# A change to a kernel

A Trainium2 kernel in Tile. Each change is traced through the code before it is run; then its result is given, and at the end why.

## The inputs

From the reference program:

~~~python
D_MODEL = 1024
BATCH = 1
SEQ = 256
DEPTH = 2
CHUNK = 64
MEM_LEN = 256
QBLOCK = 128
EPS = 1e-6
DIFF_HEADS = 4
DIFF_DK = 64
DIFF_DV = 2 * DIFF_DK
DIFF_SCALE = DIFF_DK ** -0.5
MLA_HEADS = 4
MLA_NOPE = 128
MLA_ROPE = 64
MLA_DV = 128
MLA_Q_LORA = 256
MLA_KV_LORA = 128
MLA_SCALE = (MLA_NOPE + MLA_ROPE) ** -0.5
ROPE_BASE = 10000.0
EVEN_SPLITS = (DIFF_HEADS * 2 * DIFF_DK, DIFF_HEADS * 2 * DIFF_DK, DIFF_HEADS * DIFF_DV, MLA_Q_LORA, MLA_KV_LORA, MLA_ROPE)
EVEN_IN = sum(EVEN_SPLITS)
EVEN_MIX = DIFF_HEADS * DIFF_DV + MLA_HEADS * MLA_DV
SB_HEADS = 16
SB_DH = 64
SB_WIDTH = SB_HEADS * SB_DH
SB_SCALE = SB_DH ** -0.5
XA_HEADS = 4
XA_DH = D_MODEL // XA_HEADS
D_FF = 4 * D_MODEL
N_EVEN = (DEPTH + 1) // 2
N_ODD = DEPTH // 2
kernel_name = 'chunk_causal_hybrid_diff_mla_stickbreak'
_drawn_inputs = setup_inputs
def setup_inputs(seed: int = 0) -> dict:
    key = jax.random.key(seed)
    ks = iter(jax.random.split(key, 40))
    def nrm(shape, scale):
        return jax.random.normal(next(ks), shape, jnp.float32) * scale
    def gain(shape):
        return 1.0 + nrm(shape, 0.02)
    L, E, O, D = DEPTH, N_EVEN, N_ODD, D_MODEL
    return {
        'x': nrm((BATCH, SEQ, D), 1.0),
        'mem': nrm((BATCH, MEM_LEN, D), 1.0),
        'ev_norm': gain((E, D)),
        'ev_w_in': nrm((E, D, EVEN_IN), D ** -0.5),
        'diff_lq1': nrm((E, DIFF_DK), 0.1),
        'diff_lk1': nrm((E, DIFF_DK), 0.1),
        'diff_lq2': nrm((E, DIFF_DK), 0.1),
        'diff_lk2': nrm((E, DIFF_DK), 0.1),
        'diff_subln': gain((E, DIFF_DV)),
        'mla_g_cq': gain((E, MLA_Q_LORA)),
        'mla_w_uq': nrm((E, MLA_Q_LORA, MLA_HEADS * (MLA_NOPE + MLA_ROPE)), MLA_Q_LORA ** -0.5),
        'mla_g_ckv': gain((E, MLA_KV_LORA)),
        'mla_w_ukv': nrm((E, MLA_KV_LORA, MLA_HEADS * (MLA_NOPE + MLA_DV)), MLA_KV_LORA ** -0.5),
        'ev_w_out': nrm((E, EVEN_MIX, D), EVEN_MIX ** -0.5),
        'od_norm': gain((O, D)),
        'sb_w_in': nrm((O, D, 3 * SB_WIDTH), D ** -0.5),
        'sb_w_out': nrm((O, SB_WIDTH, D), SB_WIDTH ** -0.5),
        'xa_norm': gain((L, D)),
        'xa_mem_norm': gain((L, D)),
        'xa_wq': nrm((L, D, D), D ** -0.5),
        'xa_wkv': nrm((L, D, 2 * D), D ** -0.5),
        'xa_wo': nrm((L, D, D), D ** -0.5),
        'mlp_norm': gain((L, D)),
        'mlp_w1': nrm((L, D, D_FF), D ** -0.5),
        'mlp_w2': nrm((L, D_FF, D), D_FF ** -0.5),
        'final_norm': gain((D,)),
    }
def setup_inputs(seed=0):
    import zlib
    import numpy as np
    out = dict(_drawn_inputs(seed))
    spreads = {}
    factors = {'ev_norm': 2.723,
     'diff_lk1': 3.028,
     'diff_lq2': 3.193,
     'diff_subln': 4.658,
     'mla_g_cq': 8.0,
     'mla_g_ckv': 8.0,
     'od_norm': 6.231,
     'xa_norm': 8.0,
     'xa_mem_norm': 8.0,
     'final_norm': 2.793}
    for name, (base, spread) in spreads.items():
        noise = np.random.default_rng([zlib.crc32(name.encode()), seed]).standard_normal(out[name].shape)
        drawn = base * np.exp(spread * noise) if base else spread * noise
        out[name] = __import__('jax').numpy.asarray(drawn.astype(out[name].dtype))
    for name, factor in factors.items():
        out[name] = (out[name] * factor).astype(out[name].dtype)
    return out
~~~

## The kernel

This version passes the check below. Parts that the changes do not touch are left out, as marked.

~~~python
from contextlib import ExitStack
import numpy as np
import concourse.bass as bass
import concourse.tile as tile
from concourse import mybir
from concourse._compat import with_exitstack
F32 = mybir.dt.float32
F32R = mybir.dt.float32r
AF = mybir.ActivationFunctionType
ALU = mybir.AluOpType
AX = mybir.AxisListType
P = 128
T = 256
D = 1024
KT = D // P
EPS = 1e-6
NEG = -1.0e30
LAMBDA_INIT = 0.8 - 0.6
MLA_SCALE = 192.0 ** -0.5
C_ID, C_PERM, C_ONE = 0, 128, 256
C_COS, C_SIN = 384, 640
C_ALIBI = 896
C_MLA = 1920
C_SB = 2176
C_SCAN = 2304
C_END = 2688
G_EV, G_XA, G_MLP, G_OD, G_FIN, G_MEM = 0, (8, 32), (16, 40), 24, 48, (56, 64)
G_SUB, G_CQ, G_CKV = 72, 73, 75
G_END = 76
class Split:
    def __init__(self, kb):
        self.hi = kb.act.tile([P, KT, T], F32R, name="act_hi", tag="act")
        self.lo = kb.act.tile([P, KT, T], F32R, name="act_lo", tag="act")
class Norm(Split):
    def __init__(self, kb, gain, sums=True):
        super().__init__(kb)
        self.kb, self.gain, self.sums, self.acc = kb, gain, sums, None
    def part(self, src, kt):
        nc = self.kb.nc
        g = self.kb.gains[:, self.gain + kt:self.gain + kt + 1]
        nc.scalar.activation(out=self.hi[:, kt, :], in_=src, func=AF.Copy, scale=g)
        nc.vector.scalar_tensor_tensor(out=self.lo[:, kt, :], in0=src, scalar=g,
                                       in1=self.hi[:, kt, :].bitcast(F32),
                                       op0=ALU.mult, op1=ALU.subtract)
        if self.sums:
            self.square(src)
    def square(self, src):
        kb = self.kb
        nc = kb.nc
        sq = kb.t1("sq")
        nc.scalar.activation(out=sq, in_=src, func=AF.Square)
        if self.acc is None:
            self.acc = sq
        else:
            nc.gpsimd.tensor_tensor(out=self.acc, in0=self.acc, in1=sq, op=ALU.add)
    def finish(self, nat=True, out=None):
        return self.kb.rsqrt_mean([self.acc], D, nat=nat, out=out)
class Builder:
    def __init__(self, ctx, tc, aps, out):
        self.tc, self.nc, self.aps, self.out = tc, tc.nc, aps, out
        pool = lambda name, bufs, **kw: ctx.enter_context(tc.tile_pool(name=name, bufs=bufs, **kw))
        self.const = pool("const", 1)
        self.raw = pool("raw", 4)
        self.whp = pool("whp", 4)
        self.wlp = pool("wlp", 4)
        self.act = pool("act", 10)
        self.k1 = pool("k1", 6)
        self.k2 = pool("k2", 10)
        self.k4 = pool("k4", 6)
        self.rt = pool("rt", 3)
        self.tiny = pool("tiny", 16)
        self.psum = pool("psum", 1, space=bass.MemoryType.PSUM)
        self.banks = dict(mm=3, sc=2, tr=1, po=1, sm=1)
    def t1(self, name):
        return self.k1.tile([P, T], F32, name=name, tag="k1")
    def t2(self, name, dt=F32):
        return self.k2.tile([P, 2, T], dt, name=name, tag="k2")
    def tn(self, name):
        return self.tiny.tile([P, 8], F32, name=name, tag="tiny")
    def ps(self, tag):
        return self.psum.tile([P, 512], F32, name="ps_" + tag, tag=tag, bufs=self.banks[tag])
    def ps2(self, tag):
        return self.ps(tag).rearrange("p (a b) -> p a b", a=2)
    def unit(self, name, i, width=1024):
        return self.unit_split(self.unit_load(name, i, width), 2)
    def unit_load(self, name, i, width=1024, parts=1):
        raw = self.raw.tile([P, 1024], F32, name="raw", tag="raw")[:, :width]
        w = width // parts
        for c in range(0, width, w):
            self.nc.sync.dma_start(out=raw[:, c:c + w], in_=self.aps[name][i][:, c:c + w])
        return raw
    def unit_split(self, raw, parts=1):
        nc = self.nc
        width = raw.shape[-1]
        wh = self.whp.tile([P, 1024], F32R, name="wh", tag="wh")[:, :width]
        wl = self.wlp.tile([P, 1024], F32R, name="wl", tag="wl")[:, :width]
        w = width // parts
        for c in range(0, width, w):
            s = slice(c, c + w)
            nc.scalar.copy(out=wh[:, s], in_=raw[:, s])
            nc.vector.tensor_tensor(out=wl[:, s], in0=raw[:, s], in1=wh[:, s].bitcast(F32),
                                    op=ALU.subtract)
        return wh, wl
    def passes(self, out, pairs, start=True, stop=True, pin=False, **kw):
        n = len(pairs)
        def mm(*args, **kws):
            ins = self.nc.tensor.matmul(*args, **kws)
            if pin:
                self.tc.keep_in_program_order(ins)
        for i, ((lh, ll), (rh, rl)) in enumerate(pairs):
            mm(out, lhsT=lh, rhs=rh, start=start and i == 0, stop=False, **kw)
            mm(out, lhsT=lh, rhs=rl, start=False, stop=False, **kw)
            mm(out, lhsT=ll, rhs=rh, start=False, stop=stop and i == n - 1, **kw)
    def split_into(self, hi, lo, src):
        self.nc.scalar.copy(out=hi, in_=src)
        self.nc.vector.tensor_tensor(out=lo, in0=src, in1=hi.bitcast(F32), op=ALU.subtract)
    def split2(self, name, src):
        hl = self.k4.tile([P, 4, T], F32R, name=name, tag="k4")
        self.split_into(hl[:, 0:2, :], hl[:, 2:4, :], src)
        return hl[:, 0:2, :], hl[:, 2:4, :]
    def rsqrt_mean(self, accs, n, w=T, nat=True, out=None):
        ps = self.ps("sm")
        for i, a in enumerate(accs):
            self.nc.tensor.matmul(ps[:, 0:w], lhsT=self.ones, rhs=a, start=i == 0,
                                  stop=i == len(accs) - 1)
        return self.rsqrt_of(ps, n, w, nat, out)
    def rsqrt_of(self, ps, n, w=T, nat=False, out=None):
        nc = self.nc
        if out is not None:
            r = out
        elif w == T:
            r = self.rt.tile([P, 258], F32, name="r", tag="rt")
        else:
            r = self.k2.tile([P, 512], F32, name="r", tag="k2")
        ms = self.k2.tile([P, 512], F32, name="ms", tag="k2")[:, :w]
        y = self.k2.tile([P, 512], F32, name="y", tag="k2")[:, :w]
        nc.scalar.activation(out=y, in_=ps[:, 0:w], func=AF.Ln, scale=1.0 / n, bias=self.eps)
        nc.vector.tensor_scalar(out=ms, in0=ps[:, 0:w], scalar1=1.0 / n, scalar2=EPS,
                                op0=ALU.mult, op1=ALU.add)
        nc.scalar.activation(out=y, in_=y, func=AF.Exp, scale=-0.5)
        nc.vector.tensor_tensor(out=ms, in0=ms, in1=y, op=ALU.mult)
        nc.vector.scalar_tensor_tensor(out=ms, in0=ms, scalar=-0.5, in1=y, op0=ALU.mult, op1=ALU.mult)
        nc.vector.scalar_tensor_tensor(out=r[:, 0:w], in0=ms, scalar=1.5, in1=y, op0=ALU.add,
                                       op1=ALU.mult)
        if nat:
            pt = self.ps("sm")
            for tt in range(2):
                nc.tensor.transpose(out=pt[:, tt * P:(tt + 1) * P], in_=r[:, tt * P:(tt + 1) * P],
                                    identity=self.ident)
            nc.vector.tensor_copy(out=r[:, T:T + 2], in_=pt[:, 0:T:P])
        return r
    def bc2(self, r):
        return r[:, None, 0:T].broadcast_to([P, 2, T])
    def proj_t(self, units, n, ps, i):
        wh, wl = units
        self.passes(ps[:, i, :], [((wh[:, kt * P:(kt + 1) * P], wl[:, kt * P:(kt + 1) * P]),
                                   (n.hi[:, kt, :], n.lo[:, kt, :])) for kt in range(KT)])
    def proj_pair(self, name, i, n):
        ps = self.ps2("mm")
        for k in range(2):
            self.proj_t(self.unit(name, i + k), n, ps, k)
        return ps
    def proj_nat(self, name, i, n):
        ps = self.ps2("mm")
        halves = [self.unit(name, i), self.unit(name, i + 1)]
        for tt in range(2):
            pairs = []
            for kt in range(KT):
                wh, wl = halves[kt // 4]
                s = slice((kt % 4) * T, (kt % 4 + 1) * T)
                ts = slice(tt * P, (tt + 1) * P)
                pairs.append(((n.hi[:, kt, ts], n.lo[:, kt, ts]), (wh[:, s], wl[:, s])))
            self.passes(ps[:, tt, :], pairs)
        return ps
    def evac_nat(self, dst, ps, r):
        for tt in range(2):
            self.nc.scalar.activation(out=dst[:, tt, :], in_=ps[:, tt, :], func=AF.Copy,
                                      scale=r[:, T + tt:T + tt + 1])
    def out_proj(self, name, o, nxt):
        for nt in range(KT):
            u = self.unit(name, nt)
            ps = self.ps2("mm")
            self.proj_t(u, o, ps, 0)
            h = self.hT[:, nt, :]
            self.nc.vector.tensor_tensor(out=h, in0=ps[:, 0, :], in1=h, op=ALU.add)
            nxt.part(h, nt)
    def mem_start(self, l):
        raws = []
        for i in range(2):
            m = self.raw.tile([P, 1024], F32, name="raw", tag="raw")
            self.nc.sync.dma_start(out=m, in_=self.aps["memT"][i])
            raws.append(m)
        n = self.mem_norm[l] = Norm(self, G_MEM[l], sums=l == 0)
        for kt in range(KT):
            n.part(raws[kt // 4][:, (kt % 4) * T:(kt % 4 + 1) * T], kt)
        if l == 0:
            self.rm = self.const.tile([P, 258], F32, name="rm")
            n.finish(out=self.rm)
        self.kT[l] = self.act.tile([P, KT, T], F32, name="kT", tag="act")
        self.vN[l] = self.act.tile([P, 2, D], F32, name="vN", tag="act")
        self.kv_todo[l] = list(range(8))
    def fill(self, l, count):
        nc = self.nc
        for _ in range(count):
            if not self.kv_todo[l]:
                return
            i = self.kv_todo[l].pop(0)
            n = self.mem_norm[l]
            if i < 4:
                ps = self.proj_pair("xkv%d" % l, 2 * i, n)
                nc.vector.tensor_tensor(out=self.kT[l][:, 2 * i:2 * i + 2, :], in0=ps,
                                        in1=self.bc2(self.rm), op=ALU.mult)
            else:
                ps = self.proj_nat("xkv%d" % l, 2 * i, n)
                c = (i - 4) * T
                self.evac_nat(self.vN[l][:, :, c:c + T], ps, self.rm)
    def transposes(self, p2):
        nc = self.nc
        pT = self.k4.tile([P, 2, 384], F32, name="pT", tag="k4")
        for hh in range(2):
            ps = self.ps("tr")
            for b in range(3):
                nc.tensor.transpose(out=ps[:, b * P:(b + 1) * P], in_=p2[:, hh, b * P:(b + 1) * P],
                                    identity=self.ident)
            nc.scalar.copy(out=pT[:, hh, :], in_=ps[:, 0:384])
        return pT
    def pv(self, out, pT, v0, v1):
        nc = self.nc
        nc.tensor.matmul(out, lhsT=v0, rhs=pT[:, 0:T], start=True, stop=False)
        nc.tensor.matmul(out[:, P:T], lhsT=v1, rhs=pT[:, T:384], start=False, stop=True)
    def softmax_rows(self, ps, tabs, scale, normalise):
        nc = self.nc
        lg = self.k4.tile([P, 2, 384], F32, name="lg", tag="k4")
# ... lines 234 to 250 left out
        if normalise:
            for hh in range(2):
                for tt, (a, b) in enumerate(seg):
                    c = 2 * hh + tt
                    nc.vector.tensor_scalar(out=lg[:, hh, a:b], in0=lg[:, hh, a:b],
                                            scalar1=inv[:, c:c + 1], scalar2=None, op0=ALU.mult)
        return lg, inv
    def scores(self, parts):
        ps = self.ps("sc")
        n = len(parts)
        for tt, (a, b, s) in enumerate(((0, 128, 128), (128, 384, 256))):
            for i, (q, k) in enumerate(parts):
                self.nc.tensor.matmul(ps[:, a:b], lhsT=q[:, tt * P:(tt + 1) * P], rhs=k[:, 0:s],
                                      start=i == 0, stop=i == n - 1)
        return ps
    def rope(self, dst, x, w):
        nc = self.nc
        ps = self.ps2("sm")
        nc.tensor.matmul(ps[:, 0:w, :], lhsT=self.perm, rhs=x[:, 0:w, :], start=True, stop=True)
        z = self.t2("rope_z")
        cos = self.cos[:, None, :].broadcast_to([P, w, T])
        sin = self.sin[:, None, :].broadcast_to([P, w, T])
        nc.vector.tensor_tensor(out=z[:, 0:w, :], in0=ps[:, 0:w, :], in1=sin, op=ALU.mult)
        nc.vector.tensor_tensor(out=x[:, 0:w, :], in0=x[:, 0:w, :], in1=cos, op=ALU.mult)
        for rows in dst:
            rs = slice(*rows[0])
            nc.vector.tensor_tensor(out=rows[1], in0=x[rs, 0:w, :], in1=z[rs, 0:w, :], op=ALU.add)
    def mixer0(self, n, nxt, first):
# ... lines 279 to 287 left out
        nc.vector.tensor_tensor(out=ckr, in0=ps_kv, in1=self.bc2(r), op=ALU.mult)
        def latent(x, w, gain):
            hi, lo = self.t2("lat_hi", F32R), self.t2("lat_lo", F32R)
            sq = self.t2("lat_sq")
            nc.scalar.activation(out=sq[:, 0:w, :], in_=x[:, 0:w, :], func=AF.Square)
            for i in range(w):
                g = self.gains[:, gain + i:gain + i + 1]
                nc.scalar.activation(out=hi[:, i, :], in_=x[:, i, :], func=AF.Copy, scale=g)
                nc.vector.scalar_tensor_tensor(out=lo[:, i, :], in0=x[:, i, :], scalar=g,
                                               in1=hi[:, i, :].bitcast(F32),
                                               op0=ALU.mult, op1=ALU.subtract)
            return hi, lo, self.rsqrt_mean([sq[:, i, :] for i in range(w)], P * w, nat=w == 1)
        ch, cl, r_ckv = latent(ckr, 1, G_CKV)
        qh, ql, r_cq = latent(cq, 2, G_CQ)
        def diff_proj(pr):
            ps = self.proj_nat("w_in0", 4 + 6 * pr, n)
            av = self.t2("av")
            self.evac_nat(av, ps, r)
            ps = self.proj_pair("w_in0", 6 + 6 * pr, n)
            q = self.t2("dq")
            nc.vector.scalar_tensor_tensor(out=q, in0=ps, scalar=0.125, in1=self.bc2(r),
                                           op0=ALU.mult, op1=ALU.mult)
            ps = self.proj_pair("w_in0", 8 + 6 * pr, n)
            k = self.t2("dk")
            nc.vector.tensor_tensor(out=k, in0=ps, in1=self.bc2(r), op=ALU.mult)
            return q, k, av
# ... lines 314 to 316 left out
        qk = self.act.tile([P, KT, T], F32, name="mla_qk", tag="act")
        qn, kn = qk[:, 0:4, :], qk[:, 4:8, :]
        qv = self.act.tile([P, KT, T], F32, name="mla_qv", tag="act")
# ... lines 320 to 327 left out
        for tt in range(2):
            ps = self.ps("mm")
# ... lines 330 to 345 left out
        ps = self.ps2("mm")
# ... lines 347 to 362 left out
        def mla_pair(pr):
            ps = [self.scores([(qn[:, h, :], kn[:, h, :]), (qr[:, h, :], kr)])
                  for h in (2 * pr, 2 * pr + 1)]
            p2, _ = self.softmax_rows(ps, (self.mla_mask, self.mla_mask), MLA_SCALE, True)
            pT = self.transposes(p2)
            po = self.ps2("po")
            for hh in range(2):
                c = slice((2 * pr + hh) * P, (2 * pr + hh + 1) * P)
                self.pv(po[:, hh, :], pT[:, hh, :], vb[:, 0, c], vb[:, 1, c])
            k = 4 + 2 * pr
            self.split_into(oh[:, k:k + 2, :], ol[:, k:k + 2, :], po)
        def diff_pair(pr, q, k, av):
            pd = self.k4.tile([P, 2, 384], F32, name="pd", tag="k4")
            for hd in range(2):
                h = 2 * pr + hd
                ps = [self.scores([(q[rs, hd, :], k[rs, hd, :])])
                      for rs in (slice(0, 64), slice(64, 128))]
                tab = self.alibi[:, h * T:(h + 1) * T]
                e, inv = self.softmax_rows(ps, (tab, tab), 1.0, False)
                c2 = self.tn("c2")
                nc.vector.tensor_scalar(out=c2[:, 0:2], in0=inv[:, 2:4], scalar1=self.neglam,
# ... lines 384 to 390 left out
            pT = self.transposes(pd)
            po = self.ps2("po")
            for hd in range(2):
                c = slice(hd * P, (hd + 1) * P)
                self.pv(po[:, hd, :], pT[:, hd, :], av[:, 0, c], av[:, 1, c])
            o = self.t2("do")
            nc.scalar.copy(out=o, in_=po)
            sq = self.t2("dsq")
            nc.scalar.activation(out=sq, in_=po, func=AF.Square)
            rs = self.rsqrt_mean([sq.rearrange("p a b -> p (a b)")], P, w=512, nat=False)
            nc.vector.scalar_tensor_tensor(out=o, in0=o, scalar=self.gsub,
                                           in1=rs.rearrange("p (a b) -> p a b", a=2),
                                           op0=ALU.mult, op1=ALU.mult)
            self.split_into(oh[:, 2 * pr:2 * pr + 2, :], ol[:, 2 * pr:2 * pr + 2, :], o)
        diff_pair(0, *d0)
        mla_pair(0)
        diff_pair(1, *d1)
        mla_pair(1)
        self.fill(0, 8)
        self.out_proj("w_out0", o_all, nxt)
    def mixer1(self, n, nxt):
        nc = self.nc
        o = Split(self)
        r = None
        for g in range(4):
            if r is None:
                r = n.finish()
            ps = self.proj_pair("w_in1", 6 * g, n)
            q = self.t2("sq_q")
            nc.vector.tensor_tensor(out=q, in0=ps, in1=self.bc2(r), op=ALU.mult)
            ps = self.proj_pair("w_in1", 6 * g + 2, n)
            k = self.t2("sq_k")
            nc.vector.tensor_tensor(out=k, in0=ps, in1=self.bc2(r), op=ALU.mult)
            ps = self.proj_nat("w_in1", 6 * g + 4, n)
            v = self.t2("sq_v")
            self.evac_nat(v, ps, r)
            for pp in range(2):
                ps = [self.ps("sc") for _ in range(2)]
                for tt, (a, b, s) in enumerate(((0, 128, 128), (128, 384, 256))):
                    for hh in range(2):
                        rs = slice(64 * hh, 64 * hh + 64)
                        nc.tensor.matmul(ps[hh][:, a:b], lhsT=q[rs, pp, tt * P:(tt + 1) * P],
                                         rhs=k[rs, pp, 0:s], start=True, stop=True)
                beta = self.k4.tile([P, 2, 384], F32, name="beta", tag="k4")
                keep = self.k4.tile([P, 2, 384], F32, name="keep", tag="k4")
                sfx = self.k4.tile([P, 2, 384], F32, name="sfx", tag="k4")
                for hh in range(2):
                    z, bt, kp, c = ps[hh][:, 0:384], beta[:, hh, :], keep[:, hh, :], sfx[:, hh, :]
                    diag = z.rearrange("p (b c) -> p b c", b=3)[:, 0::2, :]
                    nc.vector.tensor_tensor(out=diag, in0=diag, op=ALU.add,
                                            in1=self.sb_mask[:, None, :].broadcast_to([P, 2, P]))
                    nc.scalar.activation(out=kp, in_=z, func=AF.Sigmoid, scale=-0.125)
                    nc.scalar.activation(out=bt, in_=z, func=AF.Sigmoid, scale=0.125)
                    nc.vector.tensor_tensor_scan(out=c[:, ::-1], data0=kp[:, ::-1], data1=self.scan1,
                                                 initial=1.0, op0=ALU.mult, op1=ALU.add)
                    for a, b in ((0, 127), (128, 383)):
                        nc.vector.tensor_tensor(out=bt[:, a:b], in0=bt[:, a:b], in1=c[:, a + 1:b + 1],
                                                op=ALU.mult)
                        nc.gpsimd.memset(bt[:, b:b + 1], 0.0)
                pT = self.transposes(beta)
                po = self.ps("po")[:, 0:T]
                for blk, (a, b, t0) in enumerate(((0, 256, 0), (256, 384, 128))):
                    for hh in range(2):
                        rs = slice(64 * hh, 64 * hh + 64)
                        cs = slice((2 * pp + hh) * 64, (2 * pp + hh) * 64 + 64)
                        nc.tensor.matmul(po[rs, t0:T], lhsT=v[:, blk, cs], rhs=pT[:, hh, a:b],
                                         start=blk == 0, stop=blk == 1)
                kt = 2 * g + pp
                self.split_into(o.hi[:, kt, :], o.lo[:, kt, :], po)
        self.tc.keep_in_program_order(
            nc.scalar.preload_act_table_set("natural_log_exp_and_others"))
        self.fill(1, 2)
        self.out_proj("w_out1", o, nxt)
    def cross(self, l, n, nxt, fills):
        nc = self.nc
        o = Split(self)
        kT, vN = self.kT[l], self.vN[l]
        sc = self.tn("sc")
        r = n.finish()
        nc.vector.tensor_scalar(out=sc[:, 0:2], in0=r[:, T:T + 2], scalar1=1.0 / 16.0, scalar2=None,
                                op0=ALU.mult)
        for h in range(4):
            hs = slice(2 * h, 2 * h + 2)
            kh, kl = self.t2("xkh", F32R), self.t2("xkl", F32R)
            self.split_into(kh, kl, kT[:, hs, :])
            pq = self.proj_pair("wq%d" % l, 2 * h, n)
            qh, ql = self.t2("xqh", F32R), self.t2("xql", F32R)
            self.split_into(qh, ql, pq)
            z = self.ps2("sc")
            for tt in range(2):
                ts = slice(tt * P, (tt + 1) * P)
                self.passes(z[:, tt, :], [((qh[:, i, ts], ql[:, i, ts]), (kh[:, i, :], kl[:, i, :]))
                                          for i in range(2)])
            self.fill(1, fills[h])
            vh, vl = self.split2("xv", vN[:, :, h * T:(h + 1) * T])
            nm, sums, inv = self.tn("nm"), self.tn("sums"), self.tn("inv")
            nc.vector.tensor_reduce(out=nm[:, 0:2], in_=z, axis=AX.X, op=ALU.max, negate=True)
            nc.vector.tensor_tensor(out=nm[:, 0:2], in0=nm[:, 0:2], in1=sc[:, 0:2], op=ALU.mult)
            e = self.t2("xe")
            for tt in range(2):
                nc.scalar.activation(out=e[:, tt, :], in_=z[:, tt, :], func=AF.Exp,
                                     bias=nm[:, tt:tt + 1], scale=sc[:, tt:tt + 1],
                                     accum_out=sums[:, tt:tt + 1])
            nc.vector.reciprocal(out=inv[:, 0:2], in_=sums[:, 0:2])
            for tt in range(2):
                nc.vector.tensor_scalar(out=e[:, tt, :], in0=e[:, tt, :], scalar1=inv[:, tt:tt + 1],
                                        scalar2=None, op0=ALU.mult)
            pst = self.ps2("tr")
            for mb in range(2):
                for tt in range(2):
                    nc.tensor.transpose(out=pst[:, mb, tt * P:(tt + 1) * P],
                                        in_=e[:, tt, mb * P:(mb + 1) * P], identity=self.ident)
            ph, pl = self.split2("xp", pst)
            po = self.ps2("po")
            for i in range(2):
                c = slice(i * P, (i + 1) * P)
                self.passes(po[:, i, :], [((vh[:, mb, c], vl[:, mb, c]), (ph[:, mb, :], pl[:, mb, :]))
                                          for mb in range(2)])
            self.split_into(o.hi[:, hs, :], o.lo[:, hs, :], po)
        self.out_proj("wo%d" % l, o, nxt)
    def mlp_hidden(self, l, j, n, r):
        nc = self.nc
        ps = self.proj_pair("w1_%d" % l, 2 * j, n)
        m = self.t2("m")
        nc.vector.scalar_tensor_tensor(out=m, in0=ps, scalar=0.0, in1=self.bc2(r),
                                       op0=ALU.max, op1=ALU.mult)
        fh, fl = self.t2("fh", F32R), self.t2("fl", F32R)
        nc.scalar.activation(out=fh, in_=m, func=AF.Square)
        nc.vector.tensor_tensor(out=m, in0=m, in1=m, op=ALU.mult)
        nc.vector.tensor_tensor(out=fl, in0=m, in1=fh.bitcast(F32), op=ALU.subtract)
        return fh, fl
    def mlp(self, l, n, nxt):
        nc = self.nc
        accs = None
        fs = []
        TAIL = 2
        def w2_part(j, u, nts):
            wh, wl = u
            fh, fl = fs[j // 2]
            i = j % 2
            for nt in nts:
                s = slice(nt * P, (nt + 1) * P)
                out = accs[nt // 2][:, nt % 2, :]
                self.passes(out, [((wh[:, s], wl[:, s]), (fh[:, i, :], fl[:, i, :]))],
                            start=j == 0 and nt % 2 == 0, stop=j == 31, skip_group_check=True)
        r = None
        tail = []
        for j in range(17):
            if j < 16:
                if r is None:
                    r = n.finish(nat=False)
                fs.append(self.mlp_hidden(l, j, n, r))
            if j == 0:
                continue
            if accs is None:
                accs = [self.ps2(tag) for tag in ("sc", "sc", "tr", "po")]
            for k in (2 * j - 2, 2 * j - 1):
                u = self.unit("w2_%d" % l, k)
                if k < 32 - TAIL:
                    w2_part(k, u, range(8))
                else:
                    tail.append((k, u))
        for pr in range(4):
            for k, u in tail:
                w2_part(k, u, (2 * pr, 2 * pr + 1))
            for i in range(2):
                h = self.hT[:, 2 * pr + i, :]
                nc.vector.tensor_tensor(out=h, in0=accs[pr][:, i, :], in1=h,
                                        op=ALU.add)
                nxt.part(h, 2 * pr + i)
    def mlp_last(self, l, n):
        nc = self.nc
        TAIL = 3
        hn = self.act.tile([P, 2, D], F32, name="hn", tag="act")
        yn = self.act.tile([P, 2, D], F32, name="yn", tag="act")
        gf = self.act.tile([P, KT, T], F32, name="gf", tag="act").rearrange("p a b -> p (a b)")[:, 0:D]
        nc.sync.dma_start(out=gf, in_=self.aps["gfin"].broadcast_to([P, D]))
        fs, tail, accs = [], [], None
        pieces = [(0, 0, 512), (0, 512, 1024), (1, 0, 512), (1, 512, 768), (1, 768, 1024)]
        def w2_part(j, u, p, pin=False):
            tt, a, b = p
            wh, wl = u
            fh, fl = fs[j // 2]
            ts = slice(tt * P, (tt + 1) * P)
            s = slice(a, b)
            self.passes(accs[pieces.index(p)][:, 0:b - a], [((fh[:, j % 2, ts], fl[:, j % 2, ts]), (wh[:, s], wl[:, s]))],
                        start=j == 0, stop=j == 31, pin=pin)
        r = None
        for j in range(17):
            if j < 16:
                if r is None:
                    r = n.finish(nat=False)
                fs.append(self.mlp_hidden(l, j, n, r))
            if j == 0:
                continue
            if accs is None:
                accs = [self.ps(tag) for tag in ("sc", "sc", "tr", "po", "sm")]
            for k in (2 * j - 2, 2 * j - 1):
                u = self.unit("w2_%d" % l, k)
                if k < 32 - TAIL:
                    for p in pieces:
                        w2_part(k, u, p)
                else:
                    tail.append((k, u))
            if 4 <= j < 8:
                tt, c = (j - 4) // 2, j % 2
                pt = self.ps("mm")
                for i in range(4):
                    nc.tensor.transpose(out=pt[:, i * P:(i + 1) * P],
                                        in_=self.hT[:, 4 * c + i, tt * P:(tt + 1) * P],
                                        identity=self.ident)
                nc.scalar.copy(out=hn[:, tt, c * 512:(c + 1) * 512], in_=pt)
        sums = [self.tn("fin") for _ in range(2)]
        nc.gpsimd.tensor_scalar(out=gf, in0=gf, scalar1=-0.5, scalar2=0.0, op0=ALU.mult, op1=ALU.add)
        def gather(p, i, eng):
            tt, a, b = p
            for k, u in tail:
                w2_part(k, u, p, pin=True)
            h = hn[:, tt, a:b]
            nc.vector.tensor_tensor(out=h, in0=accs[pieces.index(p)][:, 0:b - a], in1=h, op=ALU.add)
            sq = self.k2.tile([P, 512], F32, name="sqf", tag="k2")
            nc.scalar.activation(out=sq[:, 0:b - a], in_=h, func=AF.Square,
                                 accum_out=sums[tt][:, i:i + 1])
            eng.tensor_tensor(out=yn[:, tt, a:b], in0=h, in1=gf[:, a:b], op=ALU.mult)
        def partial(tt, n):
            t = sums[tt]
            for i in range(1, n - 1):
                nc.vector.tensor_tensor(out=t[:, 0:1], in0=t[:, 0:1], in1=t[:, i:i + 1], op=ALU.add)
            nc.vector.tensor_scalar(out=t[:, 5:6], in0=t[:, 0:1], scalar1=1.0 / D, scalar2=EPS,
                                    op0=ALU.mult, op1=ALU.add)
        def rstd(tt, n):
            t = sums[tt]
            last, ms, e, y = t[:, n - 1:n], t[:, 4:5], t[:, 5:6], t[:, 6:7]
            nc.scalar.activation(out=y, in_=last, func=AF.Ln, scale=1.0 / D, bias=e)
            nc.vector.tensor_scalar(out=ms, in0=last, scalar1=1.0 / D, scalar2=e,
                                    op0=ALU.mult, op1=ALU.add)
            nc.scalar.activation(out=y, in_=y, func=AF.Exp, scale=-0.5)
            nc.vector.scalar_tensor_tensor(out=ms, in0=y, scalar=y, in1=ms, op0=ALU.mult,
                                           op1=ALU.mult)
            nc.vector.scalar_tensor_tensor(out=y, in0=ms, scalar=-3.0, in1=y, op0=ALU.add,
                                           op1=ALU.mult)
        def store(tt):
            r = sums[tt][:, 6:7]
            for c in range(2):
# ... lines 635 to 637 left out
                elif tt == 0:
                    nc.gpsimd.tensor_scalar(out=y, in0=y, scalar1=r, scalar2=0.0, op0=ALU.mult,
                                            op1=ALU.add)
                else:
                    nc.scalar.activation(out=y, in_=y, func=AF.Copy, scale=r)
                dma = nc.scalar if (tt, c) == (1, 1) else nc.sync
                dma.dma_start(out=self.out[tt * P:(tt + 1) * P, c * 512:(c + 1) * 512], in_=y)
        gather(pieces[0], 0, nc.gpsimd)
# ... lines 646 to 655 left out
    def late_constants(self):
        nc = self.nc
        self.load_c(C_COS, C_END)
        lqk = self.const.tile([P, 4, 64], F32, name="lqk")
        nc.sync.dma_start(out=lqk, in_=self.aps["lam"])
        lam = self.const.tile([P, 4], F32, name="lam")
# ... lines 662 to 664 left out
        nc.scalar.activation(out=lam[:, 0:2], in_=lam[:, 0:2], func=AF.Exp)
        nc.vector.tensor_tensor(out=lam[:, 2:3], in0=lam[:, 0:1], in1=lam[:, 1:2], op=ALU.subtract)
        nc.vector.tensor_scalar(out=lam[:, 2:3], in0=lam[:, 2:3], scalar1=LAMBDA_INIT, scalar2=-1.0,
                                op0=ALU.add, op1=ALU.mult)
        self.neglam = lam[:, 2:3]
        gsub = self.const.tile([P, 1], F32, name="gsub")
# ... lines 671 to 673 left out
    def build(self):
        nc = self.nc
        self.kT, self.vN, self.kv_todo, self.mem_norm = {}, {}, {}, {}
        self.hT = self.const.tile([P, KT, T], F32, name="hT")
        self.gains = self.const.tile([P, G_END], F32, name="gains")
        nc.scalar.preload_act_table_set("natural_log_exp_and_others")
        self.eps = self.const.tile([P, 1], F32, name="eps")
        nc.vector.memset(self.eps, EPS)
        nc.sync.dma_start(out=self.gains, in_=self.aps["gains"])
        zero = self.const.tile([P, 512], mybir.dt.bfloat16, name="zero")
        nc.vector.memset(zero, 0.0)
        warm = self.ps("sm")
        for _ in range(10):
            nc.tensor.matmul(warm, lhsT=zero[:, 0:P], rhs=zero, start=True, stop=True)
        load_x = lambda i: nc.sync.dma_start(out=self.hT[:, 2 * i:2 * i + 2, :], in_=self.aps["xT"][i])
        cst = self.const.tile([P, C_END], F32, name="cst")
        load_c = lambda a, b: nc.sync.dma_start(out=cst[:, a:b], in_=self.aps["cst"][:, a:b])
        col = lambda a, w: cst[:, a:a + w]
        self.ident, self.perm, self.ones = col(C_ID, P), col(C_PERM, P), col(C_ONE, P)
        self.cos, self.sin = col(C_COS, T), col(C_SIN, T)
        self.alibi, self.mla_mask = col(C_ALIBI, 4 * T), col(C_MLA, T)
        self.sb_mask, self.scan1 = col(C_SB, P), col(C_SCAN, 384)
        load_x(0)
        w0 = self.unit_load("w_in0", 0, 1024, 2)
        load_x(1)
        load_x(2)
        load_x(3)
        w1 = self.unit_load("w_in0", 1, 1024, 2)
        self.load_c = load_c
        load_c(0, C_COS)
        n = Norm(self, G_EV, sums=False)
        first = []
        for kt in range(KT):
            h = self.hT[:, kt, :]
            n.part(h, kt)
            sq = self.t1("sq")
            nc.gpsimd.tensor_tensor(out=sq, in0=h, in1=h, op=ALU.mult)
            if kt == 0:
                n.acc = sq
            else:
                nc.gpsimd.tensor_tensor(out=n.acc, in0=n.acc, in1=sq, op=ALU.add)
            if kt == 1:
                first.append(self.unit_split(w0, 2))
        first.append(self.unit_split(w1, 2))
        xa = Norm(self, G_XA[0])
        self.mixer0(n, xa, first)
        self.mem_start(1)
        ml = Norm(self, G_MLP[0])
        self.cross(0, xa, ml, (0,1,1,2))
        od = Norm(self, G_OD)
        self.mlp(0, ml, od)
        xa = Norm(self, G_XA[1])
        self.mixer1(od, xa)
        ml = Norm(self, G_MLP[1])
        self.cross(1, xa, ml, (0,0,1,1))
        self.mlp_last(1, ml)
@with_exitstack
def trunk_kernel(ctx: ExitStack, tc: tile.TileContext, aps, out):
    Builder(ctx, tc, aps, out).build()
def _kt_by_cols(w, cols):
    k, n = w.shape
    a = w.reshape(k // P, P, n // cols, cols).transpose(2, 1, 0, 3)
    return np.ascontiguousarray(a).reshape(n // cols, P, (k // P) * cols)
def _t_units(w):
    return _kt_by_cols(w, P)
def _nat_units(w):
    n = w.shape[1]
    a = w.reshape(2, 4, P, n // T, T).transpose(3, 0, 2, 1, 4)
    return np.ascontiguousarray(a).reshape(n // T * 2, P, 1024)
def _row_units(w):
    return np.ascontiguousarray(w).reshape(w.shape[0] // P, P, w.shape[1])
def _constants():
    c = np.zeros((P, C_END), np.float32)
# ... lines 747 to 770 left out
    c[:, C_SCAN:C_SCAN + 384] = last[::-1]
    return c
def _layout(x, mem, ev_norm, ev_w_in, diff_lq1, diff_lk1, diff_lq2, diff_lk2, diff_subln, mla_g_cq,
            mla_w_uq, mla_g_ckv, mla_w_ukv, ev_w_out, od_norm, sb_w_in, sb_w_out, xa_norm,
# ... lines 775 to 791 left out
    for pr in range(2):
        s = slice(pr * T, (pr + 1) * T)
        parts += [_nat_units(av[:, s]), _t_units(aq[:, s]), _t_units(ak[:, s])]
    a["w_in0"] = np.concatenate(parts, 0)
# ... lines 796 to 804 left out
    for g in range(4):
        s = slice(g * T, (g + 1) * T)
        parts += [_t_units(w[:, 0:1024][:, s]), _t_units(w[:, 1024:2048][:, s]),
                  _nat_units(w[:, 2048:3072][:, s])]
    a["w_in1"] = np.concatenate(parts, 0)
    a["w_out1"] = _t_units(sb_w_out[0])
    for l in range(2):
        a["wq%d" % l] = _t_units(xa_wq[l])
        a["xkv%d" % l] = np.concatenate([_t_units(xa_wkv[l][:, :D]), _nat_units(xa_wkv[l][:, D:])], 0)
        a["wo%d" % l] = _t_units(xa_wo[l])
        a["w1_%d" % l] = _t_units(mlp_w1[l])
        a["w2_%d" % l] = _row_units(mlp_w2[l])
    return {k: np.ascontiguousarray(v) for k, v in a.items()}
def kernel(**inputs):
    import concourse.bacc as bacc
# ... lines 820 to 823 left out
    for name, a in host.items():
        arrays["in_" + name] = a
        aps[name] = nc.dram_tensor("in_" + name, a.shape, mybir.dt.from_np(a.dtype),
                                   kind="ExternalInput").ap()
    out = nc.dram_tensor("out", (T, D), F32, kind="ExternalOutput").ap()
# ... lines 829 to 833 left out
~~~

## The check

Each version is built for the chip and then run in the instruction-level simulator with its race detector on. The run must end, and the outputs must be finite and agree with the reference within bounds. A version can fail by a data race, a semaphore race, a deadlock, NaN or inf, wrong values, a read of memory that it has not written, or a refusal by the build. The simulator fills memory that was never written with NaN and refuses most reads of bytes that still belong to an earlier tile. Tile gives a tile its slot at its first write; tiles of one tag take their slots in the order in which the code first writes them, while other ready work may be reordered; a deadlock over slots is found when the kernel is built.

## Change 1, to the kernel above

~~~diff
--- before.py
+++ after.py
@@ -54,6 +54,8 @@
         else:
             nc.gpsimd.tensor_tensor(out=self.acc, in0=self.acc, in1=sq, op=ALU.add)
     def finish(self, nat=True, out=None):
+        if self.gain in (G_XA[0],G_XA[1],G_MLP[0],G_MLP[1],G_OD):
+            return self.kb.rsqrt_split(self.acc, nat, out)
         return self.kb.rsqrt_mean([self.acc], D, nat=nat, out=out)
 class Builder:
     def __init__(self, ctx, tc, aps, out):
@@ -70,6 +72,7 @@
         self.rt = pool("rt", 3)
         self.tiny = pool("tiny", 16)
         self.psum = pool("psum", 1, space=bass.MemoryType.PSUM)
+        self.pin = False
         self.banks = dict(mm=3, sc=2, tr=1, po=1, sm=1)
     def t1(self, name):
         return self.k1.tile([P, T], F32, name=name, tag="k1")
@@ -101,12 +104,13 @@
             nc.vector.tensor_tensor(out=wl[:, s], in0=raw[:, s], in1=wh[:, s].bitcast(F32),
                                     op=ALU.subtract)
         return wh, wl
-    def passes(self, out, pairs, start=True, stop=True, pin=False, **kw):
+    def pinned(self, ins):
+        if self.pin:
+            self.tc.keep_in_program_order(ins)
+    def passes(self, out, pairs, start=True, stop=True, **kw):
         n = len(pairs)
         def mm(*args, **kws):
-            ins = self.nc.tensor.matmul(*args, **kws)
-            if pin:
-                self.tc.keep_in_program_order(ins)
+            self.pinned(self.nc.tensor.matmul(*args, **kws))
         for i, ((lh, ll), (rh, rl)) in enumerate(pairs):
             mm(out, lhsT=lh, rhs=rh, start=start and i == 0, stop=False, **kw)
             mm(out, lhsT=lh, rhs=rl, start=False, stop=False, **kw)
@@ -118,6 +122,16 @@
         hl = self.k4.tile([P, 4, T], F32R, name=name, tag="k4")
         self.split_into(hl[:, 0:2, :], hl[:, 2:4, :], src)
         return hl[:, 0:2, :], hl[:, 2:4, :]
+    def rsqrt_split(self, acc, nat=True, out=None):
+        ps = self.ps("sm")
+        hl = self.k2.tile([P, 2, T], F32R, name="acc_hl", tag="k2")
+        self.nc.scalar.copy(out=hl[:, 0, :], in_=acc)
+        self.nc.vector.tensor_tensor(out=hl[:, 1, :], in0=acc, in1=hl[:, 0, :].bitcast(F32),
+                                     op=ALU.subtract)
+        for i in range(2):
+            self.nc.tensor.matmul(ps[:, 0:T], lhsT=self.ones_r, rhs=hl[:, i, :], start=i == 0,
+                                  stop=i == 1)
+        return self.rsqrt_of(ps, D, T, nat, out)
     def rsqrt_mean(self, accs, n, w=T, nat=True, out=None):
         ps = self.ps("sm")
         for i, a in enumerate(accs):
@@ -176,11 +190,23 @@
         for tt in range(2):
             self.nc.scalar.activation(out=dst[:, tt, :], in_=ps[:, tt, :], func=AF.Copy,
                                       scale=r[:, T + tt:T + tt + 1])
-    def out_proj(self, name, o, nxt):
+    def out_part(self, u, ps, o, a, b):
+        wh, wl = u
+        self.passes(ps[:, 0, :], [((wh[:, kt * P:(kt + 1) * P], wl[:, kt * P:(kt + 1) * P]),
+                                   (o.hi[:, kt, :], o.lo[:, kt, :])) for kt in range(a, b)],
+                    start=a == 0, stop=b == KT)
+    def out_begin(self, name, nt, o, b):
+        u = self.unit(name, nt)
+        ps = self.ps2("mm")
+        self.out_part(u, ps, o, 0, b)
+        return u, ps, b
+    def out_proj(self, name, o, nxt, begun=()):
         for nt in range(KT):
-            u = self.unit(name, nt)
-            ps = self.ps2("mm")
-            self.proj_t(u, o, ps, 0)
+            if nt < len(begun):
+                u, ps, a = begun[nt]
+            else:
+                u, ps, a = self.unit(name, nt), self.ps2("mm"), 0
+            self.out_part(u, ps, o, a, KT)
             h = self.hT[:, nt, :]
             self.nc.vector.tensor_tensor(out=h, in0=ps[:, 0, :], in1=h, op=ALU.add)
             nxt.part(h, nt)
@@ -469,20 +495,21 @@
         r = n.finish()
         nc.vector.tensor_scalar(out=sc[:, 0:2], in0=r[:, T:T + 2], scalar1=1.0 / 16.0, scalar2=None,
                                 op0=ALU.mult)
-        for h in range(4):
-            hs = slice(2 * h, 2 * h + 2)
+        def queries(h):
             kh, kl = self.t2("xkh", F32R), self.t2("xkl", F32R)
-            self.split_into(kh, kl, kT[:, hs, :])
-            pq = self.proj_pair("wq%d" % l, 2 * h, n)
+            self.split_into(kh, kl, kT[:, 2 * h:2 * h + 2, :])
             qh, ql = self.t2("xqh", F32R), self.t2("xql", F32R)
-            self.split_into(qh, ql, pq)
+            for i in range(2):
+                ps = self.ps2("mm")
+                self.proj_t(self.unit("wq%d" % l, 2 * h + i), n, ps, 0)
+                self.split_into(qh[:, i, :], ql[:, i, :], ps[:, 0, :])
+            return qh, ql, kh, kl
+        def probs(qh, ql, kh, kl):
             z = self.ps2("sc")
             for tt in range(2):
                 ts = slice(tt * P, (tt + 1) * P)
                 self.passes(z[:, tt, :], [((qh[:, i, ts], ql[:, i, ts]), (kh[:, i, :], kl[:, i, :]))
                                           for i in range(2)])
-            self.fill(1, fills[h])
-            vh, vl = self.split2("xv", vN[:, :, h * T:(h + 1) * T])
             nm, sums, inv = self.tn("nm"), self.tn("sums"), self.tn("inv")
             nc.vector.tensor_reduce(out=nm[:, 0:2], in_=z, axis=AX.X, op=ALU.max, negate=True)
             nc.vector.tensor_tensor(out=nm[:, 0:2], in0=nm[:, 0:2], in1=sc[:, 0:2], op=ALU.mult)
@@ -495,19 +522,46 @@
             for tt in range(2):
                 nc.vector.tensor_scalar(out=e[:, tt, :], in0=e[:, tt, :], scalar1=inv[:, tt:tt + 1],
                                         scalar2=None, op0=ALU.mult)
+            return e
+        def turn(h, e):
             pst = self.ps2("tr")
             for mb in range(2):
                 for tt in range(2):
-                    nc.tensor.transpose(out=pst[:, mb, tt * P:(tt + 1) * P],
-                                        in_=e[:, tt, mb * P:(mb + 1) * P], identity=self.ident)
-            ph, pl = self.split2("xp", pst)
+                    self.pinned(nc.tensor.transpose(
+                        out=pst[:, mb, tt * P:(tt + 1) * P], in_=e[:, tt, mb * P:(mb + 1) * P],
+                        identity=self.ident))
+            return self.split2("xv", vN[:, :, h * T:(h + 1) * T]), self.split2("xp", pst)
+        def values(h, v, p):
+            (vh, vl), (ph, pl) = v, p
             po = self.ps2("po")
             for i in range(2):
                 c = slice(i * P, (i + 1) * P)
                 self.passes(po[:, i, :], [((vh[:, mb, c], vl[:, mb, c]), (ph[:, mb, :], pl[:, mb, :]))
                                           for mb in range(2)])
-            self.split_into(o.hi[:, hs, :], o.lo[:, hs, :], po)
-        self.out_proj("wo%d" % l, o, nxt)
+            self.split_into(o.hi[:, 2 * h:2 * h + 2, :], o.lo[:, 2 * h:2 * h + 2, :], po)
+        wo = "wo%d" % l
+        qk = queries(0)
+        self.fill(1, fills[4])
+        e = probs(*qk)
+        self.pin = True
+        p = None
+        for h in range(1, 4):
+            qk = queries(h)
+            turned = turn(h - 1, e)
+            if p is not None:
+                values(h - 2, *p)
+            p = turned
+            self.fill(1, fills[h - 1])
+            e = probs(*qk)
+        self.fill(1, fills[3])
+        values(2, *p)
+        p = turn(3, e)
+        begun = [self.out_begin(wo, 0, o, 6)]
+        values(3, *p)
+        begun.append(self.out_begin(wo, 1, o, 6))
+        begun.append(self.out_begin(wo, 2, o, 6))
+        self.pin = False
+        self.out_proj(wo, o, nxt, begun)
     def mlp_hidden(self, l, j, n, r):
         nc = self.nc
         ps = self.proj_pair("w1_%d" % l, 2 * j, n)
@@ -567,14 +621,14 @@
         nc.sync.dma_start(out=gf, in_=self.aps["gfin"].broadcast_to([P, D]))
         fs, tail, accs = [], [], None
         pieces = [(0, 0, 512), (0, 512, 1024), (1, 0, 512), (1, 512, 768), (1, 768, 1024)]
-        def w2_part(j, u, p, pin=False):
+        def w2_part(j, u, p):
             tt, a, b = p
             wh, wl = u
             fh, fl = fs[j // 2]
             ts = slice(tt * P, (tt + 1) * P)
             s = slice(a, b)
             self.passes(accs[pieces.index(p)][:, 0:b - a], [((fh[:, j % 2, ts], fl[:, j % 2, ts]), (wh[:, s], wl[:, s]))],
-                        start=j == 0, stop=j == 31, pin=pin)
+                        start=j == 0, stop=j == 31)
         r = None
         for j in range(17):
             if j < 16:
@@ -601,11 +655,12 @@
                                         identity=self.ident)
                 nc.scalar.copy(out=hn[:, tt, c * 512:(c + 1) * 512], in_=pt)
         sums = [self.tn("fin") for _ in range(2)]
+        self.pin = True
         nc.gpsimd.tensor_scalar(out=gf, in0=gf, scalar1=-0.5, scalar2=0.0, op0=ALU.mult, op1=ALU.add)
         def gather(p, i, eng):
             tt, a, b = p
             for k, u in tail:
-                w2_part(k, u, p, pin=True)
+                w2_part(k, u, p)
             h = hn[:, tt, a:b]
             nc.vector.tensor_tensor(out=h, in0=accs[pieces.index(p)][:, 0:b - a], in1=h, op=ALU.add)
             sq = self.k2.tile([P, 512], F32, name="sqf", tag="k2")
@@ -701,6 +756,8 @@
         w1 = self.unit_load("w_in0", 1, 1024, 2)
         self.load_c = load_c
         load_c(0, C_COS)
+        self.ones_r = self.const.tile([P, P], F32R, name="ones_r")
+        nc.scalar.copy(out=self.ones_r, in_=self.ones)
         n = Norm(self, G_EV, sums=False)
         first = []
         for kt in range(KT):
@@ -719,13 +776,13 @@
         self.mixer0(n, xa, first)
         self.mem_start(1)
         ml = Norm(self, G_MLP[0])
-        self.cross(0, xa, ml, (0,1,1,2))
+        self.cross(0, xa, ml, (0, 0, 0, 2, 1))
         od = Norm(self, G_OD)
         self.mlp(0, ml, od)
         xa = Norm(self, G_XA[1])
         self.mixer1(od, xa)
         ml = Norm(self, G_MLP[1])
-        self.cross(1, xa, ml, (0,0,1,1))
+        self.cross(1, xa, ml, (0, 0, 0, 2, 1))
         self.mlp_last(1, ml)
 @with_exitstack
 def trunk_kernel(ctx: ExitStack, tc: tile.TileContext, aps, out):
~~~

### Trace

1. Hunks in order.
 - `finish`: the gains XA, MLP and OD go to `rsqrt_split`.
 - `Builder`: new `self.pin`; the `pin` argument of `passes` becomes state read by `pinned`.
 - `rsqrt_split`: a `k2` tile `acc_hl` in F32R, one `sm` bank, two matmuls against `ones_r`.
 - `out_part`, `out_begin`, `out_proj`: projections split at kt 6; up to three `mm` banks and three `wh`/`wl` pairs stay held.
 - `cross`: split into `queries`, `probs`, `turn`, `values` and pipelined over heads; `k2`, `k4`, `sc`, `tr`, `po`, `mm`; the `fill` calls move.
 - `mlp_last`: pinning through `self.pin`.
 - `build`: `ones_r` is made; both `cross` calls get the five-entry tuple `(0, 0, 0, 2, 1)`.

2. Does `rsqrt_split` read what is written, and are its operands legal? `ones_r` is written by `nc.scalar.copy(out=self.ones_r, in_=self.ones)`, issued after `load_c(0, C_COS)`, whose columns 0 to 384 contain `C_ONE` at 256. `hl[:, 0, :]` and `hl[:, 1, :]` are both written before the matmuls. Each matmul has two F32R operands in SBUF and 256 output columns, which is half a bank. The flags are start on i = 0 and stop on i = 1. `acc` is set by `square`, since these Norms have `sums=True`. Hi plus lo reproduces the sum of squares. This hunk closes.

3. Does `out_begin` jam the `mm` or weight slots? `mm=3`, and the three `out_begin` calls take three banks after the last fills and queries have been issued. `out_proj` at nt = 0 takes `begun[0]`, adds kt 6 and 7, and its vector add frees that bank. The same holds for nt 1 and 2. At nt = 3 a new bank is needed, and bank 0 is already released in code order. `whp` and `wlp` have 4 slots: three are held, the fourth serves nt = 3, and nt = 4 takes the one freed by nt = 0. No cycle forms.

4. Accumulation flags: `start=a == 0` together with `i == 0` in `passes` gives one first matmul at kt 0. The resumed half has a = 6, so start is false and it adds to the earlier sum. Only `ps[:, 0, :]` of the bank is used, so no second group clears its bits; the Trainium skill's PSUM page says a first matmul clears the whole 2 KiB bank on its quadrants, and here it happens once per bank. `out_begin(wo, 0, o, 6)` reads kt 0 to 5, written by `values(0)`, `values(1)` and `values(2)`, all earlier in code. That closes too.

5. Slots of `k2` (10) and `k4` (6). At h = 1: `queries(1)` writes four `k2` tiles while `e(0)` is alive; `qk(0)` is spent. `turn(0)` then ends `e(0)`, and `probs(1)` writes one more. At most about nine are in demand, and the readers of older tiles precede in code. For `k4`, `turn(0)` adds two, `turn(1)` adds two, `values(0)` frees two, `turn(2)` adds two: four live at the peak. `tr=1` and `po=1` are emptied by `split2` and `split_into` before their next user.

6. `act` has 10 slots. In `cross(1)`: xa 2, o 2, `mem_norm[1]` 2, `kT[1]`, `vN[1]`, then ml 2 make 10. In `cross(0)`, before ml: xa 2, `kT[0]`, `vN[0]`, `mem_norm[1]` 2, `kT[1]`, o 2 make 9. The second tile of ml needs a release, and the last reads of xa, `kT[0]` and `vN[0]` come in `queries(3)` and `turn(3)`, ahead of ml's first write. No slot deadlock is seen.

7. Pinned order on TensorE at h = 1: projections of `queries(1)`, transposes of `turn(0)`, scores of `probs(1)`. The transposes need `e(0)`, produced by vector and scalar work on `probs(0)`, whose matmuls were issued earlier. No pinned matmul waits on a later one.

8. The moved fills. `kv_todo[1]` is 0 to 7; items 0 to 3 write `kT[1]` pairs, items 4 to 7 write `vN[1]` columns `c = (i - 4) * T`. Old counts: `cross(0)` 0+1+1+2 = 4, mixer1 2, `cross(1)` 0+0+1+1 = 2, total 8. New counts: `cross(0)` does `fills[4]` = 1, then `fills[0..2]` = 0, then `fills[3]` = 2, total 3; mixer1 2; `cross(1)` 3. The total is still 8, so nothing is left over. The question is whether each item lands before its reader.

9. Walk in item numbers. `cross(0)` runs items 0, 1, 2. `mixer1` runs `self.fill(1, 2)`: items 3 and 4. On entry to `cross(1)` all of `kT[1]` and only columns 0 to 255 of `vN[1]` are written. So every `queries(h)` read of `kT[:, 2 * h:2 * h + 2, :]` is covered.

10. The reads of `vN[1]` in `cross(1)`. After `queries(0)`, `self.fill(1, fills[4])` runs item 5: columns 256 to 511.
 - h = 1: `turn(0, e)` reads columns 0 to 255, item 4, written. `fill(1, fills[0])` is 0.
 - h = 2: `turn(1, e)` reads 256 to 511, item 5, written. `fill(1, fills[1])` is 0.
 - h = 3: `turn(2, e)` calls `self.split2("xv", vN[:, :, h * T:(h + 1) * T])` with h = 2, columns 512 to 767. That is item 6. `fill(1, fills[2])` is 0 and comes later anyway.
 - After the loop: `self.fill(1, fills[3])` runs items 6 and 7.

11. Can anything else write columns 512 to 767 earlier? `vN[1]` is created in `mem_start(1)` by `self.act.tile`, and its only writer is `evac_nat` in `fill`. Reordering of ready work cannot help: the read precedes the write in code, so the dependency is the write waiting on the read. `split_into` first does `nc.scalar.copy(out=hi, in_=src)` over both row blocks of those columns. The bytes lie in an `act` slot not yet written by `vN[1]`, and slots of this tag have passed through earlier tiles such as the norms and `kT[0]`. In the old order, item 6 was filled at h = 2 just before `vh, vl = self.split2(...)`, so this fault is new.

12. In `cross(0)` the same tuple is harmless: it reads `vN[0]`, completed by `self.fill(0, 8)` in `mixer0`, while the fills touch layer 1.

13. `mlp_last`: `self.pin = True` pins the gather matmuls as before; `build` ends after it. Nothing follows from that hunk.

14. Weighing: one fault, certain on every schedule, is `turn(2)` of `cross(1)` reading `vN[1]` columns 512 to 767 before item 6 writes them. No build refusal or deadlock was found ahead of it. The simulator is expected to stop at that read; NaN or wrong values would be only its consequences.

Verdict before the run: it reads memory that it has not written, or goes out of bounds (chance of passing: 3 in 100).

### Result

The version read memory that it had not written, or went out of bounds.

~~~text
RuntimeError: Attempt to read data for sbuf tensor vN_2078 (id: 268) accessed memory that's potentially conflicting with
  - act_hi_2081 (line 32, id: 271)
~~~

## Trying a fix

Step 10 found this fault. The tensor read, vN_2078 (id 268), fits `vN[1]`; act_hi_2081 (id 271) is likely `o.hi` of `cross(0)`, three tiles later. A repair by the fills must run item 6 before `turn(2)`; `fills[1]` is the last entry early enough, leaving item 7 to `fills[3]`.

~~~diff
--- before.py
+++ after.py
@@ -783,5 +783,5 @@
         self.mixer1(od, xa)
         ml = Norm(self, G_MLP[1])
-        self.cross(1, xa, ml, (0, 0, 0, 2, 1))
+        self.cross(1, xa, ml, (0, 1, 0, 1, 1))
         self.mlp_last(1, ml)
 @with_exitstack
~~~

In `cross(1)` item 5 still precedes `turn(1)`, item 6 now follows `values(0)` and precedes `turn(2)`, and item 7 precedes `turn(3)`. The total stays 3, so all eight items run. The pinned fill at h = 2 takes one `mm` bank and two `wh`/`wl` pairs, whose earlier readers all come before it. A slot cycle is therefore unlikely; a fault in the unreached `mlp_last` is the larger remaining risk. Chance of passing: 92 in 100.

The patched version passed the check.

The run confirms the forecast: the faulty read is gone and nothing behind it failed, `mlp_last` included; it was not run on a chip. This is a cure, since item 6 now writes its columns before `turn(2)`. Given up is one of the two fill items that stood between `probs(3)` and `values(2)`. By the order of the code, `fills[0]` or `fills[4]` could have carried item 6 as well; neither was run. The other hunks passed together.

## Why change 1 failed

The rule comes from the check: most reads of bytes that still belong to an earlier tile are refused. A lazily run producer must therefore stand before its reader in the code. Before the change, `self.fill(1, fills[h])` stood just ahead of the `xv` split of the same head, so the tuple could be checked head by head. A run on a chip would go wrong too (none was made): by the code, head 2's values would be old data of an earlier tile, so wrong numbers.

The trace in hindsight. The forecast was right. Step 10 decided it, on the item walk of step 9. Recounted: 3 + 2 + 3 = 8 items after the change, 4 + 2 + 2 = 8 before.

One phrase of step 11 is too wide: "an `act` slot not yet written by `vN[1]`". Items 4 and 5 had already written columns 0 to 511 there; only columns 512 to 1023 were unwritten at that read.

Because the simulator was reached, no build refusal or slot deadlock came first, which agrees with steps 3, 5 and 6. The patched version keeps `rsqrt_split`, `out_begin` and the pipelined `cross`, and it passed to the end; that supports the operands of step 2, the flags of step 4 and the pinned order of step 7. The trace named no second fault, and none appeared.

To carry over. When a change moves reads in a pipelined loop or re-deals lazily run producer items over call sites, number the items and check at each read that its own item has already run. An unchanged total of 8 does not show that.
